# A change to a kernel

A Trainium2 kernel in raw Bass. Each change is traced through the code before it is run; then its result is given, and at the end why.

## The inputs

From the reference program:

~~~python
D_MODEL = 1024
BATCH = 1
SEQ = 512
DEPTH = 2
N_A = DEPTH // 2
N_B = DEPTH - N_A
HEAD_DIM = 64
MEM_LEN = 256
N_MEM_HEADS = 4
MEM_WIDTH = N_MEM_HEADS * HEAD_DIM
MIX_WIDTH = D_MODEL - MEM_WIDTH
CONV_CH = MIX_WIDTH
CONV_WIDTH = 31
N_FOX_HEADS = MIX_WIDTH // HEAD_DIM
D_FF = 2816
FFN_CONV_WIDTH = 3
BLOCK_Q = 128
RMS_EPS = 1e-6
LN_EPS = 1e-5
ROPE_THETA = 10000.0
N_SB_HEADS = D_MODEL // (2 * HEAD_DIM)
N_DSA_HEADS = D_MODEL // (2 * HEAD_DIM)
N_IDX_HEADS = 4
IDX_DIM = 64
DSA_TOPK_MAX = 256
N_DIFF_HEADS = D_MODEL // (2 * HEAD_DIM)
DIFF_DIM = HEAD_DIM
D_FF_2 = ((-(-8 * D_MODEL // 3)) + 255) // 256 * 256
SB_W = N_SB_HEADS * HEAD_DIM
DSA_W = N_DSA_HEADS * HEAD_DIM
EVEN_SPLITS = (SB_W, SB_W, SB_W, DSA_W, HEAD_DIM, HEAD_DIM, N_IDX_HEADS * IDX_DIM, IDX_DIM, N_IDX_HEADS)
EVEN_IN = sum(EVEN_SPLITS)
EVEN_OUT = SB_W + DSA_W
DIFF_W = N_DIFF_HEADS * 2 * DIFF_DIM
N_EVEN = (DEPTH + 1) // 2
N_ODD = DEPTH // 2
ALPHA = (2 * DEPTH) ** 0.25
def setup_inputs(seed=0):
    out = dict(first_inputs(seed))
    for name, value in second_inputs(seed + 1).items():
        if name != "x":
            out[name + "_2"] = value
    return out
def setup_inputs(seed=0):
    import zlib
    import numpy as np
    out = dict(_drawn_inputs(seed))
    spreads = {}
    factors = {'b_glu': 3.468,
     'ln_b': 3.742,
     'g_kv': 2.741,
     'g_mem': 8.0,
     'b_mod_2': 4.014,
     'lam_q1_2': 6.522,
     'lam_k1_2': 5.073,
     'lam_q2_2': 4.9,
     'lam_k2_2': 8.0,
     'subln_g_2': 22.841,
     'b_dw_f': 3.641}
    for name, (base, spread) in spreads.items():
        noise = np.random.default_rng([zlib.crc32(name.encode()), seed]).standard_normal(out[name].shape)
        drawn = base * np.exp(spread * noise) if base else spread * noise
        out[name] = jnp.asarray(drawn.astype(out[name].dtype))
    for name, factor in factors.items():
        out[name] = (out[name] * factor).astype(out[name].dtype)
    return out
~~~

## The kernel

This version passes the check below. Parts that the changes do not touch are left out, as marked.

~~~python
import itertools
import math
from contextlib import ExitStack
import concourse.bass as bass
from concourse import mybir
F32 = mybir.dt.float32
F32R = mybir.dt.float32r
B16 = mybir.dt.bfloat16
I32 = mybir.dt.int32
ACT = mybir.ActivationFunctionType
ALU = mybir.AluOpType
AX = mybir.AxisListType
P = 128
# ... lines 14 to 26 left out
RING = 6
OUT_BANK = 7
# ... lines 29 to 38 left out
STRIP = 256
# ... lines 40 to 50 left out
def build(nc, a, out):
    ctx = ExitStack()
    with ctx:
# ... lines 54 to 59 left out
        ident = sb("ident", [P, P])
# ... lines 61 to 65 left out
        before = sb("before", [P, P])
# ... lines 67 to 192 left out
        ps = ctx.enter_context(nc.psum_tensor("ps", [P, 8, SEQ], F32))
# ... lines 194 to 204 left out
        class Signal:
            made = []
# ... lines 207 to 228 left out
        bank_read = [Signal("bank_read%d" % b, "pool") for b in range(RING)]
        tile_done = Signal("tile_done", "pe")
# ... lines 231 to 255 left out
        parts, lows = Signal("parts", "dve"), Signal("lows", "dve")
# ... lines 257 to 262 left out
        def start_signals(eng, name):
            for s in Signal.made:
# ... lines 265 to 275 left out
        no_errands = NoErrands()
        class Strip:
            made = []
            landed = [0, 0]
            def __init__(self, form, kt, pieces, width, tokens, gain):
                self.n, self.slot, self.part = len(Strip.made), len(Strip.made) % 2, len(Strip.made) % SLOTS
                Strip.made.append(self)
# ... lines 283 to 293 left out
        class Tile:
            made = []
            ring = itertools.cycle(range(RING))
            def __init__(self, strip, f):
                self.strip, self.f = strip, f
                self.bank = next(Tile.ring)
                self.slot = len(Tile.made) % 4
                Tile.made.append(self)
                self.done = tile_done.reserve(1) + 1
                self.free = bank_read[self.bank].reserve(1)
                self.read = self.free + 1
# ... lines 305 to 315 left out
        def split_high(act, n):
            if n >= len(Strip.made):
                return
            st = Strip.made[n]
            act.wait_ge(raw_landed[st.slot], st.all_landed)
            if n >= SLOTS:
                act.wait_ge(tile_done.sem, Strip.made[n - SLOTS].tiles[-1].done)
# ... lines 323 to 329 left out
        def split_high_part(act, st, part, signal):
            half = slice(part * st.size // 2, (part + 1) * st.size // 2)
            act.wait_ge(raw_landed[st.slot], st.all_landed)
            act.activation(wH[:, st.part, half], raw[:, st.slot, half], ACT.Copy).then_inc(signal, 1)
        def split_low_part(dve, st, part, signal):
# ... lines 335 to 338 left out
            dve.tensor_tensor(wL[:, st.part, half], raw[:, st.slot, half], wH[:, st.part, half].bitcast(F32), ALU.subtract
                              ).then_inc(signal, 1)
        def split_low(dve, n):
            if n >= len(Strip.made):
                return
            st = Strip.made[n]
# ... lines 345 to 353 left out
            last.then_inc(weights_low.sem, 1)
        class Run:
            def __init__(self, form, count, kt, pieces, take, width=STRIP, tokens=SEQ, gain=None, order=None, lead=0):
                self.form, self.kt, self.take, self.lead = form, kt, take, lead
                self.strips = [Strip(form, kt, pieces(s), width, tokens, gain(s) if gain else None) for s in range(count)]
# ... lines 359 to 365 stand in the diff
                pe.wait_ge(bank_read[tile.bank].sem, tile.free)
                pe.wait_ge(weights_high.sem, START + n + 1)
                groups = list(tile.groups())
                for dst, operands in groups:
                    for t, (wp, hp) in enumerate(((wH, srcH), (wH, srcL), (wL, srcH))):
# ... lines 371 to 378 left out
            def multiply_gated(self, pe, pair, srcH, srcL, gate):
                tiles = [t for st in pair for t in st.tiles]
                into = {t: next(t.groups()) for t in tiles}
                order = self.order or list(range(self.kt))
                together = self.kt - 2
                def high(tile, k):
                    dst, operands = into[tile]
                    pe.matmul(dst, *operands(wH, srcH, k), start=(k == order[0]), stop=False)
                def weight_low(tile, k):
                    dst, operands = into[tile]
                    return pe.matmul(dst, *operands(wL, srcH, k), start=False, stop=False)
# ... lines 390 to 395 stand in the diff
                for some, i, new in rounds + [(tiles, i, True) for i in range(lead, together)]:
                    k = order[i]
                    if new:
                        gate.high(pe, k)
                    for tile in some:
                        if i == 0:
                            pe.wait_ge(bank_read[tile.bank].sem, tile.free)
# ... lines 403 to 413 left out
                    if i:
                        if new:
                            gate.low(pe, order[i - 1])
                        for tile in some:
                            low(tile, order[i - 1])
                for n, tile in enumerate(tiles):
                    for k in order[together:]:
# ... lines 421 to 424 left out
                    for k in order[together - 1:]:
# ... lines 426 to 429 left out
            def multiply(self, pe, srcH, srcL, gate=None):
                first = 0
                if gate:
                    first = min(2, len(self.strips))
                    self.multiply_gated(pe, self.strips[:first], srcH, srcL, gate)
                    for st in self.strips[:first]:
                        self.errands.tensor(pe, st)
                if self.prepare is not None:
                    self.prepare.statistics(pe)
                for st in self.strips[first:]:
                    for tile in st.tiles:
                        for _ in self.tile_steps(pe, tile, srcH, srcL):
                            pass
                    self.errands.tensor(pe, st)
            def open_scalar(self, act, st):
                if self.prepare is not None and st is self.strips[0]:
                    self.prepare.root(act)
            def open_vector(self, dve, st):
                if self.prepare is not None and st is self.strips[0]:
                    self.prepare.invert(dve)
# ... lines 450 to 468 left out
        class Take:
# ... lines 470 to 474 left out
            def scalar(self, act):
                for s, st in self.numbered():
# ... lines 477 to 479 left out
                    self.run.errands.scalar(act, st)
            def vector(self, dve):
                for s, st in self.numbered():
# ... lines 483 to 485 left out
                    self.run.errands.vector(dve, st)
# ... lines 487 to 496 left out
            def ready(self, pe, tile):
                pe.wait_ge(bank_read[tile.bank].sem, tile.read)
        class TakeCopy(Take):
            def __init__(self, dst, scale=1.0):
                self.dst, self.scale = dst, scale
            def scalar_take(self, act, s, st):
                tile = st.tiles[0]
                act.wait_ge(tile_done.sem, tile.done)
                act.activation(self.dst[:, 2 * s, :], ps[:, tile.bank, :], ACT.Copy, scale=self.scale).then_inc(bank_read[tile.bank].sem, 1)
            def vector_take(self, dve, s, st):
                tile = st.tiles[1]
                dve.wait_ge(tile_done.sem, tile.done)
                dve.tensor_scalar(self.dst[:, 2 * s + 1, :], ps[:, tile.bank, :], self.scale, None, ALU.mult).then_inc(bank_read[tile.bank].sem, 1)
        class TakeByScalar(Take):
            def __init__(self, dst, n=SEQ, first=0, scale=1.0):
                self.dst, self.n, self.first, self.scale = dst, n, first, scale
            def scalar_tile(self, act, tile):
                act.wait_ge(tile_done.sem, tile.done)
                act.activation(self.dst[:, self.first + tile.f, 0:self.n], ps[:, tile.bank, 0:self.n], ACT.Copy, scale=self.scale
                               ).then_inc(bank_read[tile.bank].sem, 1)
        class TakeScaled(Take):
            def __init__(self, dst, scale=lambda s: 1.0):
                self.dst, self.scale = dst, scale
            def vector_tile(self, dve, tile):
                dve.wait_ge(tile_done.sem, tile.done)
                dve.scalar_tensor_tensor(self.dst(tile.strip.s, tile.f), ps[:, tile.bank, :], self.scale(tile.strip.s), rstd[:, :], ALU.mult, ALU.mult
                                         ).then_inc(bank_read[tile.bank].sem, 1)
        class TakeValues(Take):
# ... lines 525 to 530 left out
            def scalar_tile(self, act, tile):
                if tile.f == 0:
                    to, values = self.halves(tile)
                    act.wait_ge(tile_done.sem, tile.done)
                    act.activation(to, values, ACT.Copy).then_inc(bank_read[tile.bank].sem, 1)
            def vector_tile(self, dve, tile):
                if tile.f == 1:
                    to, values = self.halves(tile)
                    dve.wait_ge(tile_done.sem, tile.done)
                    dve.tensor_copy(to, values).then_inc(bank_read[tile.bank].sem, 1)
        class TakeScaledValues(Take):
            def __init__(self, dst, root):
                self.dst, self.root = dst, root
            def scalar_tile(self, act, tile):
# ... lines 545 to 551 left out
                last.then_inc(bank_read[tile.bank].sem, 1)
        class TakeMemV(Take):
            def __init__(self, layer):
                self.layer = layer
            def scalar_tile(self, act, tile):
                act.wait_ge(tile_done.sem, tile.done)
                act.activation(memV[:, 2 * self.layer:2 * self.layer + 2, :], ps[:, tile.bank, 0:2 * MEM].rearrange("p (t c) -> p t c", t=2),
                               ACT.Copy).then_inc(bank_read[tile.bank].sem, 1)
        class TakeRope(Take):
# ... lines 561 to 577 left out
            def vector_tile(self, dve, tile):
# ... lines 579 to 581 left out
                dve.scalar_tensor_tensor(to, ps[:, tile.bank, :], scale, cosT[:, :], ALU.mult, ALU.mult
                                         ).then_inc(bank_read[tile.bank].sem, 1)
# ... lines 584 to 588 left out
        class TakeSparse(TakeRope):
# ... lines 590 to 596 left out
            def scalar_tile(self, act, tile):
                if (tile.strip.s, tile.f) in self.ROPED:
                    super().scalar_tile(act, tile)
                else:
                    act.wait_ge(tile_done.sem, tile.done)
                    act.activation(angle[:, 0, :], ps[:, tile.bank, :], ACT.Copy).then_inc(bank_read[tile.bank].sem, 1)
# ... lines 603 to 614 left out
        class TakeResidual(Take):
# ... lines 616 to 625 left out
            def scalar_take(self, act, s, st):
# ... lines 627 to 632 left out
                for tile in st.tiles:
                    k, x = 2 * s + tile.f, xT[:, 2 * s + tile.f, :]
                    act.wait_ge(bank_read[tile.bank].sem, tile.read)
# ... lines 636 to 640 left out
            def vector_take(self, dve, s, st):
                for tile in st.tiles:
                    t, x = ps[:, tile.bank, :], xT[:, 2 * s + tile.f, :]
                    dve.wait_ge(tile_done.sem, tile.done)
                    if self.gain is None:
                        dve.tensor_tensor(x, t, x, ALU.add).then_inc(bank_read[tile.bank].sem, 1)
                    else:
                        g = self.gain + 2 * s + tile.f
                        dve.scalar_tensor_tensor(x, t, mod_plus[:, g:g + 1], x, ALU.mult, ALU.add).then_inc(bank_read[tile.bank].sem, 1)
# ... lines 650 to 684 left out
        class TakeLast(TakeResidual):
# ... lines 686 to 693 left out
            def scalar_take(self, act, s, st):
# ... lines 695 to 699 left out
                for tile in st.tiles:
                    k, x = 2 * s + tile.f, xT[:, 2 * s + tile.f, :]
                    act.wait_ge(bank_read[tile.bank].sem, tile.read)
# ... lines 703 to 706 left out
            def take(self, dve, s, tile):
                k = 2 * s + tile.f
                dve.wait_ge(tile_done.sem, tile.done)
                dve.scalar_tensor_tensor(xT[:, k, :], ps[:, tile.bank, :], mod_plus[:, self.gain + k:self.gain + k + 1], xT[:, k, :],
                                         ALU.mult, ALU.add).then_inc(bank_read[tile.bank].sem, 1)
# ... lines 712 to 755 left out
        class TakeGlu(Take):
# ... lines 757 to 765 left out
            def vector_take(self, dve, s, st):
                value, gate_in = st.tiles
                dve.wait_ge(gates.sem, self.gate0 + s + 1)
                dve.sem_inc(bank_read[gate_in.bank].sem, 1)
                dve.scalar_tensor_tensor(conv_v[:, s, :], ps[:, value.bank, :], col("b_glu", s),
                                         tmpA[:, s % 2, :], ALU.add, ALU.mult).then_inc(bank_read[value.bank].sem, 1)
                dve.drain().then_inc(glu_done.sem, 1)
        class TakeForget(Take):
# ... lines 774 to 776 left out
            def scalar_tile(self, act, tile):
                act.wait_ge(bank_read[tile.bank].sem, tile.read)
# ... lines 779 to 786 left out
            def vector(self, dve):
# ... lines 788 to 790 left out
                dve.tensor_tensor(gate[0:FOX, :], ps[0:FOX, tile.bank, :], rstd[0:FOX, :], ALU.mult
                                  ).then_inc(bank_read[tile.bank].sem, 1)
# ... lines 793 to 803 left out
        class TakeFF(Take):
# ... lines 805 to 818 left out
            def scalar(self, act):
# ... lines 820 to 822 left out
                for s in range(self.count + 1):
# ... lines 824 to 840 left out
                    if s < self.count:
                        self.run.errands.scalar(act, st)
# ... lines 843 to 845 left out
            def vector(self, dve):
# ... lines 847 to 849 left out
                for s in range(self.count + 1):
                    u, v = s % 2, (s - 1) % 2
                    if s < self.count:
# ... lines 853 to 855 left out
                        for tile in st.tiles:
                            dve.wait_ge(tile_done.sem, tile.done)
                            last = dve.tensor_tensor(ff_up[:, 2 * u + tile.f, :], ps[:, tile.bank, :], rstd[:, :], ALU.mult)
                            last.then_inc(bank_read[tile.bank].sem, 1)
# ... lines 860 to 863 left out
                    if s < self.count:
                        self.run.errands.vector_first(dve, st)
# ... lines 866 to 875 left out
                    if s < self.count:
                        self.run.errands.vector(dve, st)
# ... lines 878 to 885 left out
            def vector_plain(self, dve):
                for s, st in self.numbered():
# ... lines 888 to 891 left out
                    dve.sem_inc(bank_read[gate_in.bank].sem, 1)
                    dve.tensor_tensor(ff_tmp[:, s % 2, :], ps[:, value.bank, :], tmpB[:, s % 2, :], ALU.mult).then_inc(ff_prod.sem, 1)
                    dve.drain().then_inc(bank_read[value.bank].sem, 1)
# ... lines 895 to 908 left out
            for g in range(QT):
                last = pe.matmul(ps[GROUP * g:GROUP * g + GROUP, bank, 0:P], weight[:, 0:GROUP], src[:, g * P:g * P + P], start=start, stop=stop)
            return last
        def spread_quarters(pe, bank, src, row=0):
            for g in range(QT):
# ... lines 914 to 919 stand in the diff
        def fetch_table(act, function):
            c = next(unused_columns)
            act.activation(small[:, c:c + 1], eps_ln, function)
        def fetch_root(act):
            act.activation(spare, eps_ln, ACT.Sqrt)
# ... lines 925 to 950 left out
        class NormParts(Parts):
            def __init__(self, take, gname, k0, bname=None, shift=None, scale=None):
                self.take, self.gname, self.bname, self.k0, self.shift, self.scale = take, gname, bname, k0, shift, scale
                self.modulated = shift is not None
                self.summed0, self.root0, self.part0 = summed.reserve(2 if bname else 1), roots.reserve(1), parts.reserve(KD)
                self.spread0, self.inverted0 = spread_out.reserve(2 if bname else 1), inverted.reserve(1)
                if bname:
# ... lines 958 to 962 left out
            def tensor(self, pe):
                last = self.take.run.strips[-1].tiles
                if self.bname:
# ... lines 966 to 969 left out
                if self.bname:
                    for tile in last:
                        pe.wait_ge(bank_read[tile.bank].sem, tile.read)
                        done = sum_quarters(pe, 6, mean_of, xT[:, KD - 2 + tile.f, :], False, tile.f == 1)
                    done.then_inc(summed.sem, 1)
                for tile in last:
                    pe.wait_ge(squares.sem, self.take.square0 + KD - 1 + tile.f)
                    done = sum_quarters(pe, 7, mean_of, tmpA[:, tile.slot, :], False, tile.f == 1)
                done.then_inc(summed.sem, 1)
                if self.bname:
# ... lines 980 to 985 stand in the diff
                    pe.wait_ge(inverted.sem, self.inverted0 + 1)
                spread_quarters(pe, 7, quarter_inv).then_inc(spread_out.sem, 1)
            def scalar(self, act):
                act.wait_ge(summed.sem, self.summed0 + 1)
                if self.bname:
# ... lines 991 to 996 left out
                for k in range(KD):
                    act.wait_ge(parts.sem, self.part0 + k + 1)
                    if self.modulated:
                        to_shift = shift_col[:, k:k + 1] if self.bname else mod[:, self.shift + k:self.shift + k + 1]
# ... lines 1001 to 1004 left out
                    else:
                        act.activation(xT[:, k, :], xT[:, k, :], ACT.Identity, bias=col(self.bname, self.k0 + k)
                                       ).then_inc(highs.sem, 1)
                if self.modulated:
                    for k in range(KD):
                        if self.bname:
# ... lines 1011 to 1013 left out
            def centre(self, dve, k):
                if self.bname and k < KD:
# ... lines 1016 to 1020 left out
            def vector(self, dve):
                if self.bname:
                    b0 = row_of[self.bname] + self.k0
# ... lines 1024 to 1042 left out
                dve.wait_ge(spread_out.sem, self.spread0 + (2 if self.bname else 1))
                for k in range(KD):
                    dve.scalar_tensor_tensor(xT[:, k, :], xT[:, k, :], col(self.gname, self.k0 + k), ps[:, 7, :],
                                             ALU.mult, ALU.mult).then_inc(parts.sem, 1)
# ... lines 1047 to 1062 left out
                pass
        class Products(Stage):
            def __init__(self, prepare, *made, source=None, apart=False):
                super().__init__()
                self.prepare, self.runs, self.apart = prepare, made, apart
# ... lines 1068 to 1073 stand in the diff
                    run.multiply(pe, self.sourceH, self.sourceL, self.prepare.gate if n == 0 else None)
            def scalar(self, act):
                self.prepare.scalar(act)
                for run in self.runs:
                    run.take.scalar(act)
            def vector(self, dve):
                self.prepare.vector(dve)
                for run in self.runs:
                    run.take.vector(dve)
        class FeedForward(Stage):
            apart = False
            def __init__(self, prepare, up, down, last, gain=None, conv=None, aside=None, errands=None):
                super().__init__()
                self.prepare = prepare
                self.parts = []
                for n, (first, count) in enumerate(THIRDS):
                    go_up = Run("A", count, KD, up(first), TakeFF(first, conv))
                    go_down = Run("A", D // STRIP, count, plain(down, 0, first, count),
                                  last if first + count == FT else TakeResidual(gain, aside=aside, step0=n * (D // STRIP)), lead=3)
# ... lines 1093 to 1098 stand in the diff
                        for run in pair:
                            run.errands = errands
                            strips.extend(run.strips)
                    errands.plan(strips)
            def tensor(self, pe):
                self.prepare.tensor(pe)
                for n, (up, down) in enumerate(self.parts):
                    up.multiply(pe, hH, hL, self.prepare.gate if n == 0 else None)
                    down.multiply(pe, gH, gL, up.take.gate)
            def scalar(self, act):
                self.prepare.scalar(act)
                for up, down in self.parts:
                    up.take.scalar(act)
                    down.take.scalar(act)
            def vector(self, dve):
                self.prepare.vector(dve)
                for up, down in self.parts:
# ... lines 1116 to 1123 left out
        class PairGate:
            def __init__(self, pairs):
                self.order = [p.out for p in pairs]
                self.high0, self.low0 = highs.reserve(len(pairs)), lows.reserve(len(pairs))
            def high(self, pe, k):
                if k in self.order:
                    pe.wait_ge(highs.sem, self.high0 + self.order.index(k) + 1)
            def low(self, pe, k):
                if k in self.order:
                    pe.wait_ge(lows.sem, self.low0 + self.order.index(k) + 1)
        class Gates(Parts):
            def __init__(self, *gates):
                self.gates, self.gate = gates, self
            def high(self, pe, k):
                for g in self.gates:
                    g.high(pe, k)
            def low(self, pe, k):
                for g in self.gates:
# ... lines 1142 to 1149 stand in the diff
                n = len(self.units)
                self.deep, self.outs, self.first_use = n if deep is None else deep, outs or [OUT_BANK] * len(pairs), dict(first_use)
                self.banks = [(sets if t < self.deep else deep_sets)[t % len(sets if t < self.deep else deep_sets)] for t in range(n)]
                self.buffers = list(sets) + [b for b in deep_sets or () if b not in sets]
                lags = [1 if t >= self.deep else 0 for t in range(n)]
# ... lines 1155 to 1162 left out
                self.before = [(bank_read[b], bank_read[b].count) for first in sets for b in (first, first + 1) if b < RING]
                self.last_split, self.last_fill = last_split, fill[-1].strips[-1].tiles[-1] if fill else None
                self.late = late
                self.plan(pace)
            def plan(self, pace):
# ... lines 1168 to 1173 left out
                upto = pace or self.slots
# ... lines 1175 to 1178 left out
                self.copies, self.takes = [[] for _ in range(self.slots + 3)], [[] for _ in range(self.slots + 3)]
# ... lines 1180 to 1191 left out
            def out(self, n):
                return ps[:, self.outs[n], :]
# ... lines 1194 to 1198 left out
            def logits(self, pe, t):
# ... lines 1200 to 1202 left out
                if used and t < self.deep:
                    pe.wait_ge(turned_act.sem, self.tact0 + 2 * used[-1] + 2)
                if not used:
                    for signal, count in self.first_use.get(bank, ()):
                        pe.wait_ge(signal.sem, count)
                if qt == 0:
                    pair.ready(pe)
                for hh in range(2):
                    lo = hh * DH
                    if used and t >= self.deep:
# ... lines 1213 to 1221 left out
            def turn(self, pe, t):
                n, pair, qt = self.units[t]
                pe.wait_ge(scaled.sem, self.scaled0 + t + 1)
                for hh in range(pair.heads):
                    for k in range(self.seen(t) // P):
                        mm = pe.transpose(ps[:, self.bank(t) + hh, k * P:k * P + P], self.prob(t, hh)[:, k * P:k * P + P], ident[:, :])
                    if t >= self.deep:
                        mm.then_inc(turned_in.sem, 2 // pair.heads)
                if t < self.deep:
                    mm.then_inc(turned_in.sem, 2)
            def value(self, pe, t):
                n, pair, qt = self.units[t]
                pe.wait_ge(turned_act.sem, self.tact0 + 2 * t + 2)
                if t == 0 and self.values_ready:
                    self.values_ready(pe)
                if qt == 0:
                    used = [e for e in range(n) if self.outs[e] == self.outs[n]]
                    if not used:
                        for signal, count in self.first_use.get(self.outs[n], ()):
                            pe.wait_ge(signal.sem, count)
# ... lines 1242 to 1255 left out
                        for tile in st.tiles:
                            yield from run.tile_steps(pe, tile, *self.source)
            def tensor(self, pe):
                for signal, count in self.before:
                    pe.wait_ge(signal.sem, count)
# ... lines 1261 to 1270 stand in the diff
                        self.value(pe, t)
                    for _ in range(self.steps[s] - half):
                        next(fill)
                    if self.norm:
                        self.norm.tensor_slot(pe, s)
                    if self.beside:
                        self.beside.tensor_slot(pe, s)
                if self.outs[-2] != OUT_BANK:
# ... lines 1279 to 1284 left out
            def copy_turned(self, act, t):
                heads, seen, bank = self.units[t][1].heads, self.seen(t), self.bank(t)
                step = 1 if t >= self.deep else heads
# ... lines 1288 to 1292 left out
            def scalar(self, act):
                units = len(self.units)
                for s in range(self.slots + 1):
# ... lines 1296 to 1298 left out
                    for t in self.turned_at[s]:
                        if t >= self.deep:
# ... lines 1301 to 1310 left out
                    for t in self.turned_at[s]:
                        if t < self.deep:
                            self.copy_turned(act, t)
                    for tile in self.copies[s]:
                        tile.strip.run.take.scalar_tile(act, tile)
                        if tile is tile.strip.tiles[-1] and (tile is not self.last_fill or self.last_split is None):
                            split_high(act, tile.strip.n + 2)
                    if self.last_split and s == self.last_split[0]:
# ... lines 1319 to 1321 left out
                    if self.late:
                        self.late.scalar_slot(act, s)
# ... lines 1324 to 1343 left out
            def vector(self, dve):
                units = len(self.units)
                for s in range(self.slots + 1):
# ... lines 1347 to 1359 left out
                    for t in self.scaled_at[s]:
                        if t >= self.deep:
# ... lines 1362 to 1369 left out
                    for tile in self.copies[s - 1] if s else ():
                        if tile is tile.strip.tiles[-1] and (tile is not self.last_fill or self.last_split is None):
                            split_low(dve, tile.strip.n + 2)
                    if self.last_split and s == self.last_split[1]:
                        split_low(dve, self.last_fill.strip.n + 2)
                    for t in self.scaled_at[s]:
                        if t < self.deep:
# ... lines 1377 to 1396 left out
        class NormGate(PairGate):
# ... lines 1398 to 1400 left out
            def high(self, pe, k):
                if k == 0:
                    pe.wait_ge(normed.sem, self.norm.normed0 + HeadNorm.FIRST)
# ... lines 1404 to 1408 left out
        class HeadNorm:
# ... lines 1410 to 1424 left out
            def mean(self, pe, batch):
                if batch == 0:
                    for signal, count in self.free:
                        pe.wait_ge(signal.sem, count)
# ... lines 1429 to 1498 left out
        class GateRows:
            def __init__(self, forget, mixed, first):
                self.forget, self.mixed, self.first = forget, mixed, first
            def load(self, pool):
# ... lines 1503 to 1505 left out
                for p in range(FOX // 2):
                    if p >= 2:
                        pool.wait_ge(max_in.sem, self.mixed.max0 + 8 * (self.first + p - 1))
# ... lines 1509 to 1772 left out
        class ConvNorm(Parts):
# ... lines 1774 to 1797 left out
            def spread_mean(self, pe):
                pe.wait_ge(self.free[0][0].sem, self.free[0][1])
# ... lines 1800 to 1802 left out
            def spread_root(self, pe):
                pe.wait_ge(self.free[1][0].sem, self.free[1][1])
# ... lines 1805 to 1810 left out
            def scalar(self, act):
                act.wait_ge(inverted.sem, self.inverted0 + 1)
                act.activation(quarter_inv, quarter_std, ACT.Sqrt).then_inc(roots.sem, 1)
                for k in range(NCONV):
                    act.wait_ge(parts.sem, self.part0 + k + 1)
# ... lines 1816 to 1833 left out
            def vector(self, dve):
# ... lines 1835 to 1839 left out
                for k in range(NCONV):
                    dve.scalar_tensor_tensor(conv_y[:, k, :], conv_y[:, k, :], col("ln_g", k), ps[:, 1, :], ALU.mult, ALU.mult
                                             ).then_inc(parts.sem, 1)
# ... lines 1843 to 1866 left out
        class Opening(Stage):
# ... lines 1868 to 1881 left out
            def gain_turned(self, pe):
                pe.wait_ge(gain_in, 16)
                pe.transpose(ps[:, 4, 0:GAINS], vec_rows[0:GAINS, 0, :], ident[0:GAINS, 0:GAINS]).then_inc(vectors_turned, 1)
            def columns_turned(self, pe):
# ... lines 1886 to 1888 left out
                for j in range(VT):
                    last = pe.transpose(ps[:, 4 + j // 4, j % 4 * P:j % 4 * P + P], vec_rows[:, j, :], ident[:, :])
                last.then_inc(vectors_turned, 1)
            def side(self, pe):
                yield from self.raw_turn.steps(pe)
                yield from self.mem_turn.steps(pe)
# ... lines 1895 to 1901 stand in the diff
                pe.wait_ge(columns_taken, 2)
                for run, strips in ((self.glu, self.glu.strips[1:]), (self.q_mem, self.q_mem.strips)):
                    for st in strips:
                        for tile in st.tiles:
                            for _ in run.tile_steps(pe, tile, hH, hL):
                                next(side, None)
                for run in self.mem:
                    for tile in run.strips[0].tiles:
                        for _ in run.tile_steps(pe, tile, mH, mL):
# ... lines 1911 to 1962 left out
            def convolve(self, dve, count):
                for _ in range(count):
                    next(self.rounds, None)
            def vector(self, dve):
                self.rounds = self.conv.rounds(dve)
                dve.wait_ge(constants_in, 1)
                dve.tensor_copy(ident16[:, :], ident[:, :])
# ... lines 1970 to 2162 left out
        class Stick(Stage):
            apart = False
            FIRST = {0: 0, 1: 512, 3: 896, 2: 1024}
            PAIRS = 4
# ... lines 2167 to 2182 left out
            def logits(self, pe, i):
# ... lines 2184 to 2186 left out
                for k, f in self.FIRST.items():
                    n = SEQ - k * P
                    if i == 0:
                        for b in (f // SEQ, 3 + f // SEQ):
                            pe.wait_ge(self.free[b][0].sem, self.free[b][1])
# ... lines 2192 to 2281 left out
        class Output(Stage):
# ... lines 2283 to 2294 left out
            def load(self, pool, mixed):
                pool.wait_ge(value_in.sem, mixed.value0 + len(mixed.units))
# ... lines 2297 to 2301 left out
            def turn(self, pe, n):
                h, t = n // QT, n % QT
                bank, tile = self.blocks[n]
                if tile is not None:
                    pe.wait_ge(bank_read[bank].sem, tile.read)
# ... lines 2307 to 2314 left out
            def tensor(self, pe):
# ... lines 2316 to 2320 left out
                pe.wait_ge(bank_read[self.last_tile.bank].sem, self.last_tile.read)
# ... lines 2322 to 2329 left out
                pe.transpose(ps[:, self.STATS, P:2 * P], quarter_std, ident[:, :]).then_inc(std_turned.sem, 1)
# ... lines 2331 to 2355 left out
            def vector(self, dve):
                mixed = accq[:, P:2 * P]
# ... lines 2358 to 2397 left out
        def made(run, s, f):
# ... lines 2399 to 2410 left out
        opening.norm = ConvNorm(opening.conv)
# ... lines 2412 to 2414 left out
        def conv_ff(l, residual, last, aside=None):
            FeedForward(LateRoot(residual), lambda t: pairs_of(a["w_up"][l], t * P, a["w_up"][l], FF + t * P), a["w_down"][l], last, conv=l,
                        aside=aside, errands=ModulationShare(modulation, l * MOD_PARTS // 2, MOD_PARTS // 2))
        residual = TakeResidual(then="split", norm=("g_ffn", 0))
        use_banks(2, 3, 4, 5, 0, 1)
        Products(ConvGate(opening.norm, mem_mixed.gate), Run("A", 4, KD, plain(a["w_out"][0]), residual, order=[6, 7, 0, 1, 2, 3, 4, 5]), source=heads)
# ... lines 2421 to 2436 left out
        order = [("q", 0), ("k", 1), ("q", 1), ("k", 2), ("q", 2)]
        rest = Run("A", 5, KD, lambda s: strip_of(w_b if order[s][0] == "q" else w, order[s][1] * STRIP),
                   TakeScaled(lambda s, f: (foxQ if order[s][0] == "q" else foxK)[:, 2 * order[s][1] + f, :],
                              lambda s: SCALE if order[s][0] == "q" else 1.0),
                   gain=lambda s: of_q if order[s][0] == "q" else of_kv)
# ... lines 2442 to 2447 left out
        def fox_pair(p):
            key = made(ahead, 1, p % 2) if p < 2 else made(rest, 2 * (p // 2) - 1, p % 2)
            return Pair(foxQ[:, p, :], foxK[:, p, :], lambda k, hh: foxV[:, k, p * P + hh * DH:p * P + hh * DH + DH], p,
                        both(made(rest, 2 * (p // 2), p % 2), key), row=fox_row(p))
# ... lines 2452 to 2455 left out
        mixed = Mixed([mem_pair(q_mem1[:, p, :], 1, p, 6 + p, made(ahead, 0, p)) for p in range(2)] + [fox_pair(p) for p in range(6)],
                      (3, 5), (rest,), pace=22, values_ready=fox_values_ready, deep=24, deep_sets=(0, 3, 5),
                      outs=[2, OUT_BANK] * 4, first_use={b: [(bank_read[e], bank_read[e].count) for e in late]
                                                         for b, late in ((0, (0, 1)), (2, (2,)))},
                      last_split=(23, 24), late=forget.take)
        rows, fox_mixed = GateRows(forget.take, mixed, 2), mixed
        use_banks(*range(RING))
        residual = TakeResidual(then="split", norm=("g_ffn", KD))
        Products(Gates(mixed.gate), Run("A", 4, KD, plain(a["w_out"][1]), residual), source=heads)
# ... lines 2465 to 2468 left out
        def gated_ff(l, residual, last):
            FeedForward(NormParts(residual, "ln_mix_g", KD * l, "ln_mix_b", modulate(l, 3), modulate(l, 4)),
                        lambda t: pairs_of(a["w_gate_2"][l], t * P, a["w_up_2"][l], t * P), a["w_down_2"][l], last, gain=modulate(l, 5))
        w_e = a["w_in_even_2"][0]
        prepare = NormParts(last, "g_final", 0, None, modulate(0, 0), modulate(0, 1))
# ... lines 2474 to 2483 left out
        Products(prepare, *even_runs)
        choose = Choose(sparse_run.take, [st for run in even_runs for st in run.strips])
        for run in even_runs:
            run.errands = choose
        stick = Stick(choose, stick_runs)
        def sparse_pair(p):
            return Pair(spQ[:, p, :], spK[:, 0, :], lambda k, hh: spV[:, k, 0:DH], 4 + p,
                        both(made(sparse_q, p // 2, p % 2), sparse_run.take.keys_ready), row="chosen", folded=True)
# ... lines 2492 to 2494 left out
        mixed = Mixed([sparse_pair(p) for p in range(4)], (1, 3, 5), values_ready=sparse_values_ready, deep=0, deep_sets=(1, 3, 5),
                      outs=[0, OUT_BANK, 0, OUT_BANK], first_use={5: [(lows, stick.gate.low0 + stick.PAIRS)]})
        mixed.before.append((stick_wt, stick.wt0 + 4 * stick.PAIRS))
        residual, last = TakeResidual(modulate(0, 2), "sums"), TakeResidual(modulate(0, 5), "sums")
        Products(Gates(stick.gate, mixed.gate), Run("A", 4, KD, plain(a["w_out_even_2"][0]), residual), source=heads)
# ... lines 2500 to 2507 left out
        Products(NormParts(last, "ln_ffn_g", 0, "ln_ffn_b", modulate(1, 0), modulate(1, 1)), ahead, dif_values)
        use_banks(0, 1)
        rest = Run("A", 6, KD, strip_pairs(2), dif_take(2))
# ... lines 2511 to 2518 left out
        def dif_pair(p):
            run, s = (ahead, p) if p < 2 else (rest, p - 2)
            return Pair(difQ[:, p, :], difK[:, p, :], lambda k, hh: difV[:, k, p * P:p * P + P], p,
                        both(made(run, s, 0), made(run, s, 1)), row=dif_row(p), blend=True, folded=True)
        def dif_values_ready(pe):
# ... lines 2524 to 2530 stand in the diff
        residual, last = TakeResidual(modulate(1, 2), "sums"), TakeLast(modulate(1, 5), ("ln_ffn_g", KD))
        Products(Gates(mixed.gate), Run("A", 4, KD, plain(a["w_out_odd_2"][0]), residual), source=heads)
        gated_ff(1, residual, last)
        output = Output(last)
        vector_loads, first_vector_loads = [], []
# ... lines 2536 to 2544 left out
        def _(sp):
# ... lines 2546 to 2560 left out
        def _(pool):
# ... lines 2562 to 2565 left out
            pool.memset(ident[:, :], 0.0)
# ... lines 2567 to 2574 left out
            pool.affine_select(out=ident[:, :], in_=ident[:, :], compare_op=ALU.not_equal, fill=1.0, base=0,
# ... lines 2576 to 2598 left out
        def _(pe):
# ... lines 2600 to 2609 left out
        def _(act):
# ... lines 2611 to 2621 left out
        def _(dve):
# ... lines 2623 to 2648 left out
~~~

## The check

Each version is built for the chip and then run in the instruction-level simulator with its race detector on. The run must end, and the outputs must be finite and agree with the reference within bounds. A version can fail by a data race, a semaphore race, a deadlock, NaN or inf, wrong values, a read of memory that it has not written, or a refusal by the build. The simulator fills memory that was never written with NaN and refuses most reads of bytes that still belong to an earlier tile.

## Change 1, to the kernel above

~~~diff
--- before.py
+++ after.py
@@ -359,7 +359,7 @@
                 for s, st in enumerate(self.strips):
                     st.run, st.s = self, s
                 loads.extend(self.strips)
-                self.prepare, self.order, self.errands = None, order, no_errands
+                self.prepare, self.order, self.errands, self.busy = None, order, no_errands, 0
                 take.attach(self)
             def tile_steps(self, pe, tile, srcH, srcL):
                 n, last_group = tile.strip.n, None
@@ -390,6 +390,9 @@
                 def low(tile, k):
                     dst, operands = into[tile]
                     return pe.matmul(dst, *operands(wH, srcL, k), start=False, stop=(k == order[-1]))
+                if self.busy:
+                    pe.wait_ge(bank_read[tiles[0].bank].sem, tiles[0].free)
+                    keep_busy(pe, tiles[0].bank, self.busy)
                 lead = self.lead if len(pair) > 1 else 0
                 first, second = pair[0].tiles, pair[-1].tiles
                 rounds = [(first, i, True) for i in range(lead)] + [(second, i, False) for i in range(lead)]
@@ -914,6 +917,9 @@
                 r = GROUP * g + row
                 last = pe.matmul(ps[:, bank, g * P:g * P + P], ident[:, r:r + 1].broadcast_to([P, P]), src, start=True, stop=True)
             return last
+        def keep_busy(pe, bank, count):
+            for _ in range(count):
+                pe.matmul(ps[:, bank, 0:P], ident[:, :], ident[:, :], start=True, stop=True)
         quarter_mean, quarter_square = rstd[:, 0:P], rstd[:, P:2 * P]
         quarter_std, quarter_inv, quarter_var = rstd[:, 2 * P:3 * P], rstd[:, 3 * P:4 * P], accq[:, 0:P]
         unused_columns = iter(range(88, 128))
@@ -980,6 +986,8 @@
                     pe.wait_ge(means.sem, self.mean0 + 1)
                     pe.wait_ge(squares.sem, self.square0 + 1)
                     spread_quarters(pe, 6, quarter_mean).then_inc(spread_out.sem, 1)
+                pe.wait_ge(bank_read[self.following.bank].sem, self.following.free)
+                keep_busy(pe, self.following.bank, 4 if self.bname else 6)
                 if self.bname:
                     pe.wait_ge(roots.sem, self.root0 + 1)
                 else:
@@ -1068,6 +1076,8 @@
                 self.sourceH, self.sourceL = source or (hH, hL)
                 if isinstance(prepare, LateRoot):
                     made[0].prepare = prepare
+                if isinstance(prepare, NormParts):
+                    prepare.following, made[0].busy = made[0].strips[0].tiles[0], 6
             def tensor(self, pe):
                 self.prepare.tensor(pe)
                 for n, run in enumerate(self.runs):
@@ -1093,6 +1103,8 @@
                     self.parts.append((go_up, go_down))
                 if isinstance(prepare, LateRoot):
                     self.parts[0][0].prepare = prepare
+                if isinstance(prepare, NormParts):
+                    prepare.following, self.parts[0][0].busy = self.parts[0][0].strips[0].tiles[0], 6
                 if errands:
                     strips = []
                     for pair in self.parts:
@@ -1142,8 +1154,9 @@
                     g.low(pe, k)
         class Mixed(Stage):
             def __init__(self, pairs, sets, fill=(), pace=None, values_ready=None, apart=False, source=(hH, hL), norm=None, beside=None, probs=tmpB, turns=probsT,
-                         deep=None, deep_sets=None, outs=None, first_use=(), last_split=None, late=None):
+                         busy=(), busy_bank=0, deep=None, deep_sets=None, outs=None, first_use=(), last_split=None, late=None):
                 super().__init__()
+                self.busy, self.busy_bank = dict(busy), busy_bank
                 self.pairs, self.sets, self.fill, self.apart, self.source = pairs, sets, fill, apart, source
                 self.values_ready, self.norm, self.beside, self.probs, self.turns = values_ready, norm, beside, probs, turns
                 self.units = [(n, pair, qt) for n, pair in enumerate(pairs) for qt in range(QT)]
@@ -1261,10 +1274,13 @@
                 fill, units = self.filling(pe), len(self.units)
                 for s in range(self.slots):
                     half = -(-self.steps[s] // 2)
+                    logits_wait, turns_wait = self.busy.get(s, (0, 0))
+                    keep_busy(pe, self.busy_bank, logits_wait)
                     if s < units:
                         self.logits(pe, s)
                     for _ in range(half):
                         next(fill)
+                    keep_busy(pe, self.busy_bank, turns_wait)
                     for t in self.turned_at[s]:
                         self.turn(pe, t)
                     for t in self.valued_at[s]:
@@ -1895,7 +1911,9 @@
                 yield from self.conv.taps(pe, self.mem_turn, self.glu.take)
             def tensor(self, pe):
                 pe.wait_ge(constants_in, 1)
+                keep_busy(pe, 0, 11)
                 self.gain_turned(pe)
+                keep_busy(pe, 0, 6)
                 self.gate.between = self.columns_turned
                 self.glu.multiply_gated(pe, self.glu.strips[:1], hH, hL, self.gate)
                 side = self.side(pe)
@@ -2524,7 +2542,7 @@
             for st in dif_values.strips:
                 for tile in st.tiles:
                     dif_values.take.ready(pe, tile)
-        mixed = Mixed([dif_pair(p) for p in range(8)], (3, 5), (rest,), pace=24, values_ready=dif_values_ready, norm=HeadNorm(),
+        mixed = Mixed([dif_pair(p) for p in range(8)], (3, 5), (rest,), pace=24, values_ready=dif_values_ready, norm=HeadNorm(), busy={**{s: (3, 2) for s in range(25, 32)}, 32: (0, 8)}, busy_bank=1,
                       outs=[2, OUT_BANK] * 4, first_use={2: [(bank_read[2], bank_read[2].count)]}, last_split=(31, 32))
         use_banks(*range(RING))
         dif_mixed = mixed
~~~

### Trace

1. Hunks in order.
- `Run.__init__` adds `busy = 0`.
- `multiply_gated` adds a wait on `bank_read[tiles[0].bank]` and dummy products into that bank.
- `keep_busy` is new: `count` products of `ident` with `ident` into `ps[:, bank, 0:P]`, no semaphore increment.
- `NormParts.tensor` adds a wait on the bank of `self.following`, then 4 or 6 dummies.
- `Products` and `FeedForward` set `prepare.following` and `busy = 6` when `prepare` is a `NormParts`.
- `Mixed` takes `busy` and `busy_bank`, and issues dummies before the logits and before the turns of a slot.
- `Opening.tensor` adds 11 and 6 dummies in bank 0.
- The differential `Mixed` gets `(3, 2)` for slots 25 to 31 and `(0, 8)` for slot 32, all in bank 1.

2. Is the dummy product legal? Both operands are `ident[:, :]`, SBUF, 128 by 128, the array's size. The output is 128 fp32 columns, 512 bytes of a 2 KiB bank, at column 0. `spread_quarters` already takes `ident` as a matmul operand and `turn` takes it as the transpose identity. TensorE reads SBUF and writes PSUM. The operation is legal.

3. What does `start=True` do to bits? The Trainium skill's PSUM page says `first_mm` clears written bits over the whole 2 KiB bank on the quadrants written, here all four. So a dummy harms any accumulation open in that bank. The question for each place is whether a group is open there, and whether another engine still reads that bank.

4. `multiply_gated`, with `busy = 6`. The new lines wait `bank_read[tiles[0].bank] >= tiles[0].free`, then write six dummies. No group of the tile is open yet: the first real product comes in the rounds, with `start=(k == order[0])`, and overwrites. The dummies and the real products share the PE queue, and the PSUM page states that matmuls complete in program order. The later `i == 0` wait has the same count and passes again. `Opening` calls this method on `self.glu`, whose `busy` stays 0, so nothing is added there.

5. Does `NormParts.tensor` always have `following`? The printed constructions are `gated_ff`, the `g_final` one, the `ln_ffn_g` one and the second `gated_ff`. All go to `FeedForward` or `Products`, and both constructors set it before the streams are emitted. `made[0].strips[0].tiles[0]` needs tiles at construction; `Mixed.__init__` already reads `fill[-1].strips[-1].tiles[-1]` there. The name is defined.

6. Can the early dummies in `NormParts` meet an old reader? Statistics are in banks 6 and 7; ring tiles have banks 0 to 5. For `gated_ff(1)`, `use_banks(*range(RING))` precedes the output run: eight tiles take 0, 1, 2, 3, 4, 5, 0, 1, so `following` has bank 2. Its `free` count is reached only when `TakeResidual.vector_take` has read the previous tile, since `then_inc` sits on the reading `tensor_tensor` or `scalar_tensor_tensor`. The bank's older user `outs` 2 lies before that tile's own products on the PE. The wait is sufficient there. For the other three instances the same tile count applies.

7. Can that wait hang? At this point the PE has issued every tile of the preceding run and waited for squares made after the takes, in the `squares` line. The readers of an older tile in the bank need only `tile_done`. Neither takes a later PE instruction, so no cycle forms. The highs gate still follows as before.

8. Are bits in banks 6 and 7 disturbed? Both sums in `NormParts.tensor` have ended, and `spread_quarters` uses `start=True`. The dummies go to a different bank, and zero regions do not cross banks.

9. `Opening`. `pe.wait_ge(constants_in, 1)` precedes the 11 dummies, and the DVE uses the same wait before `tensor_copy(ident16, ident)`, so `ident` is written. `gain_turned` writes bank 4 and `columns_turned` writes from bank 4 upward. Bank 0 has no printed earlier user; `glu`'s first tile starts later on the same queue. The six further dummies come before `multiply_gated`, so no group in bank 0 is open.

10. `Mixed` defaults: `busy=()` gives an empty dict, `self.busy.get(s, (0, 0))` gives zeros, and `keep_busy` loops zero times. The other mixes are unchanged.

11. The differential `Mixed`: what uses bank 1? Logit sets `(3, 5)` take 3, 4, 5, 6; outputs take 2 and 7. `use_banks(0, 1)` gives `rest` twelve tiles in banks 0, 1, 0, 1 and so on; tile 11, the last, is in bank 1. With `pace=24`, the fill is meant for slots 0 to 23. Thus at slot 25 no fill group should be open in bank 1.

12. Has tile 11 been read by slot 25? There is no new wait on `bank_read[1]`. `pair.ready` for pair 6 at slot 24 covers strip 4, tiles 8 and 9; pair 7, covering tile 11, is waited for only at slot 28. So `ready` does not close slots 25 to 27. What remains is indirect: `turn` waits `scaled`, and `value` waits `turned_act`, both signals of engines that also take tiles. If unit 23 is turned in slot 24, the PE has seen scaling 23; whether the take of tile 11 precedes that depends on `takes` and the DVE lines, which are left out. A wait in `HeadNorm.mean` on `self.free` can also cover it, and the entries of `free` are left out. This is open, not proven a race.

13. Does `HeadNorm` hold bank 1 in slots 25 to 32? Its `tensor_slot` runs each slot, and its banks stand in omitted lines. If a spread were in bank 1 and read by the DVE while dummies write, it would be a collision under the PSUM page. The printed lines name no such bank.

14. Tail: slot 32 has no logits (32 units, 0 to 31), so `(0, 8)` adds eight dummies before the last turns. The next run's tile in bank 1 follows on the PE with its own `start`.

15. Weighing. Gated runs, `NormParts` and `Opening` are closed by the `bank_read` waits, queue order and `start=True`. The riskiest new access is the bank 1 dummy at slot 25, held by the fill ending in slot 23 and by the chain of `scaled` and `turned_act` through a full slot; its exact closing line is not printed. If it fails, a data race on bank 1 comes first. No printed line establishes a fault, so the forecast is a pass with that reservation.

Verdict before the run: it passes the check (chance of passing: 64 in 100).

### Result

The version failed with a data race.

~~~text
PsumBankConflict: PSUM bank conflict (core 0): Activation READ(ps) and the earlier PE WRITE(ps) both use PSUM bank 1, partitions 0-31, and nothing orders them: the earlier instruction is PE instruction #9277 and engine Activation is only synchronized with PE instructions through #9271.
Prior Instruction I-11973 :  PE Matmult out=[dt.float32@ps_set+512:[[4096, 128], [1, 128]]] in=[dt.float32@ident_set:[[128, 128], [1, 128]], dt.float32@ident_set:[[128, 128], [1, 128]]] start_tensor_calc=True stop_tensor_calc=True tile_size=(128, 128) tile_position=(0, 0) 
Current Instruction I-16946 : ACT Activation wait:S[tile_done]>=329 out=[dt.float32@tmpA_set+65536:[[2048, 32], [1, 512]]] in=[dt.float32@ps_set+512:[[4096, 32], [1, 512]], 0, 1, 0] func=ActivationFunctionType.Copy 
Prior Instruction Traceback:
  File
~~~

## Trying a fix

Step 12 left this open. Activation's copy, after `tile_done` 329, reads bank 1 (`ps_set+512`), likely tile 11 of `rest`; PE #9277 is a dummy, beyond #9271. The printed dummies need a `bank_read` wait. Slot 28 already waits through `pair.ready`; waiting earlier might deadlock. The traceback is cut.

~~~diff
--- before.py
+++ after.py
@@ -1276,4 +1276,6 @@
                     half = -(-self.steps[s] // 2)
                     logits_wait, turns_wait = self.busy.get(s, (0, 0))
+                    if s in self.busy and self.last_fill is not None:
+                        pe.wait_ge(bank_read[self.last_fill.bank].sem, self.last_fill.read)
                     keep_busy(pe, self.busy_bank, logits_wait)
                     if s < units:
@@ -2543,5 +2545,5 @@
                 for tile in st.tiles:
                     dif_values.take.ready(pe, tile)
-        mixed = Mixed([dif_pair(p) for p in range(8)], (3, 5), (rest,), pace=24, values_ready=dif_values_ready, norm=HeadNorm(), busy={**{s: (3, 2) for s in range(25, 32)}, 32: (0, 8)}, busy_bank=1,
+        mixed = Mixed([dif_pair(p) for p in range(8)], (3, 5), (rest,), pace=24, values_ready=dif_values_ready, norm=HeadNorm(), busy={**{s: (3, 2) for s in range(28, 32)}, 32: (0, 8)}, busy_bank=1,
                       outs=[2, OUT_BANK] * 4, first_use={2: [(bank_read[2], bank_read[2].count)]}, last_split=(31, 32))
         use_banks(*range(RING))
~~~

The last fill tile is tile 11 in bank 1, so its `read` count orders both readers before any dummy. At slot 28 `logits` already needs that tile ready, so the earlier wait should add no cycle. Dummies of slots 25 to 27 go. The remaining risk is a left-out `HeadNorm` line that uses bank 1, or a later fault hidden by this one. Chance of passing: 77 in 100.

The patched version passed the check.

The pass confirms that a wait on `last_fill.read` with a start at slot 28 orders the bank 1 accesses; no hunk was run alone, and the patched version was not run on a chip. It cures the fault but gives up the 15 dummies of slots 25 to 27. "waiting earlier might deadlock" and "orders both readers" rest on left-out lines. The waits repeated in slots 29 to 32 add no order.

## Why change 1 failed

The rule comes from the Trainium skill's PSUM page: two engines' accesses to one bank and quadrant must be ordered. Before the change, `tile_steps` protected bank 1 by waiting for `tile.free`, and `HeadNorm.mean`, whose banks are not printed, waits for `self.free`. A chip could be harmed: the page reports wrong reads on collision, and a dummy also replaces columns 0 to 127 before a late read.

The trace in hindsight. Step 12 reached the right place and noted "There is no new wait on `bank_read[1]`", but step 15 then relied on the chain of `scaled` and `turned_act`. That chain was never run through one slot.

In `Mixed.scalar`, `copy_turned` for slot s precedes `for tile in self.copies[s]`. A `turned_act` wait met in slot 24 therefore covers no tile copied in slot 24 or later. The lines that fix the slot in which tile 11 is copied are left out, so that it is copied so late is inferred from the message. The first three dummies of slot 25 stand before `self.logits(pe, s)` and that slot's `turn` and `value`, so no wait of slot 25 helps them. The other leg, `scaled`, runs through left-out lines, and "nothing orders them" shows that it did not close the gap.

Step 11 took `pace=24` to end the matmuls by slot 23; even so, finished matmuls are not finished reads. Every `NormParts` and `multiply_gated` dummy got a `bank_read` wait, and those of `Mixed` did not.

Step 13 left a second suspicion about `HeadNorm` and bank 1. The message names no such pair, and the patched version, with its dummies from slot 28 on, passed without a conflict there.

To carry over. When filler matmuls are put into a PSUM bank, find the waits before them that cover the bank's last accesses by ACT and DVE. A signal counts only if the access is ordered before its increment, by the engine's own order or through waits of other engines.
